# A change to a kernel

A Trainium2 kernel in Tile. Each change is traced through the code before it is run; then its result is given, and at the end why.

## The inputs

From the reference program:

~~~python
D_MODEL = 1024
BATCH = 1
SEQ = 256
DEPTH = 2
DEC_BATCH = 8
DEC_SEQ = 1
PAST_LEN = 2048
PAGE_SIZE = 128
D_MIX = D_MODEL
SSD_W = D_MIX // 2
SSD_HEAD_DIM = 64
SSD_H = SSD_W // SSD_HEAD_DIM
SSD_N = 64
SSD_G = 2
SSD_CONV_W = 4
SSD_CONV_DIM = SSD_W + 2 * SSD_G * SSD_N
CHUNK = 128
RWKV_W = D_MIX // 4
RWKV_N = 64
RWKV_H = RWKV_W // RWKV_N
W_LORA = 32
A_LORA = 32
G_LORA = 64
RWKV_FEAT = 3 * RWKV_W + W_LORA + A_LORA + G_LORA
RWKV_GN_EPS = RWKV_N * 1e-5
GLA_W = D_MIX - SSD_W - RWKV_W
GLA_H = 4
GLA_DV = GLA_W // GLA_H
GLA_DK = GLA_DV // 2
GK_LORA = 16
GATE_NORMALIZER = 16.0
IN_SIZES = (SSD_W, SSD_CONV_DIM, SSD_H, RWKV_FEAT, GLA_H * GLA_DK, GLA_H * GLA_DK, GLA_W, GK_LORA, GLA_W)
IN_DIM = SSD_W + SSD_CONV_DIM + SSD_H + RWKV_FEAT + 2 * GLA_H * GLA_DK + GLA_W + GK_LORA + GLA_W
F_DENSE = ((8 * D_MODEL // 3 + 127) // 128) * 128
N_EXPERTS = 8
TOP_K = 2
F_EXPERT = D_MODEL
N_DENSE = (DEPTH + 1) // 2
N_MOE = DEPTH // 2
LN_EPS = 1e-5
RMS_EPS = 1e-6
~~~

The reference program's inputs, by name, type and shape:

~~~text
x_prompt: float32 [1, 256, 1024]
x_sample: float32 [8, 1, 1024]
c_prompt: float32 [1, 1024]
c_sample: float32 [8, 1024]
state_ssd: float32 [2, 8, 8, 64, 64]
state_ssd_conv: float32 [2, 8, 3, 768]
state_rwkv: float32 [2, 8, 4, 64, 64]
state_rwkv_shift: float32 [2, 8, 896]
state_gla: float32 [2, 8, 4, 32, 64]
w_ada: float32 [2, 1024, 6144]
b_ada: float32 [2, 6144]
w_in: float32 [2, 1024, 2968]
w_out: float32 [2, 1024, 1024]
ssd_conv_w: float32 [2, 4, 768]
ssd_conv_b: float32 [2, 768]
ssd_dt_bias: float32 [2, 8]
ssd_a_log: float32 [2, 8]
ssd_d: float32 [2, 8]
ssd_norm_g: float32 [2, 512]
rwkv_mu: float32 [2, 896]
rwkv_w0: float32 [2, 256]
rwkv_w2: float32 [2, 32, 256]
rwkv_a0: float32 [2, 256]
rwkv_a2: float32 [2, 32, 256]
rwkv_g2: float32 [2, 64, 256]
rwkv_k_k: float32 [2, 256]
rwkv_k_a: float32 [2, 256]
rwkv_r_k: float32 [2, 4, 64]
rwkv_ln_g: float32 [2, 256]
rwkv_ln_b: float32 [2, 256]
gla_w_gk2: float32 [2, 16, 128]
gla_b_gk: float32 [2, 128]
gla_norm_g: float32 [2, 64]
ln_mix_g: float32 [2, 1024]
ln_mix_b: float32 [2, 1024]
ln_ffn_g: float32 [2, 1024]
ln_ffn_b: float32 [2, 1024]
ffn_w_gate: float32 [1, 1024, 2816]
ffn_w_up: float32 [1, 1024, 2816]
ffn_w_down: float32 [1, 2816, 1024]
moe_router: float32 [1, 1024, 8]
moe_w_gate: float32 [1, 8, 1024, 1024]
moe_w_up: float32 [1, 8, 1024, 1024]
moe_w_down: float32 [1, 8, 1024, 1024]
~~~

## The kernel

This version passes the check below. Parts that the changes do not touch are left out, as marked.

~~~python
import numpy as np
import concourse.bass as bass
import concourse.tile as tile
from concourse import mybir
F32 = mybir.dt.float32
F32R = mybir.dt.float32r
U32 = mybir.dt.uint32
AF = mybir.ActivationFunctionType
OP = mybir.AluOpType
AX = mybir.AxisListType
PSUM = bass.MemoryType.PSUM
L, D, T, NB = 2, 1024, 256, 8
TT = T + NB
ALPHA = (2.0 * L) ** 0.25
FD, NE, FE = 2816, 8, 1024
NFD = FD // 128
RW0 = 1288
IN_TILES = (
    [[(RW0 + 768, 128)], [(1280, 8), (None, 24), (2696, 16)]]
    + [[(RW0 + c, 128)] for c in (256, 384, 0, 128, 512, 640)]
    + [[(512 + c, 128)] for c in range(0, 768, 128)]
    + [[(2184 + c, 128)] for c in range(0, 512, 128)]
    + [[(c, 128)] for c in range(0, 512, 128)]
    + [[(2712 + c, 128)] for c in range(0, 256, 128)])
PCOLS = {}
_at = 0
for _n, _w in [("b_ada", 48), ("lnm_g", 8), ("lnm_b", 8), ("lnf_g", 8), ("lnf_b", 8),
               ("conv_w", 24), ("conv_b", 6), ("norm_g", 4), ("ssd_d", 4), ("mu", 7),
               ("w0", 2), ("a0", 2), ("kk", 2), ("ka", 2), ("rk", 2), ("rlg", 2), ("rlb", 2),
               ("bgk", 1), ("glag", 1), ("dtb", 1), ("alog", 1),
               ("lora", 256), ("gk2", 128)]:
    PCOLS[_n] = (_at, _w)
    _at += _w
NP_ = _at
LV = (64, 32, 16, 8, 4, 2, 1)
CCOLS = {}
_at = 0
for _n, _w in [("ident", 128), ("blk", 128), ("mrw", 256), ("lt", 7 * 128), ("lm1", 128),
               ("causal", 128), ("ids", 64),
               ("lsc", 2), ("scn", 256), ("iota", 128)]:
    CCOLS[_n] = (_at, _w)
    _at += _w
NC_ = _at
def _constants():
    c = np.zeros((128, NC_), np.float32)
    i = np.arange(128)
    p, f = i[:, None], i[None, :]
    def put(name, a):
        o, w = CCOLS[name]
        c[: a.shape[0], o:o + w] = a.reshape(a.shape[0], w)
    put("ident", (p == f).astype(np.float32))
    put("blk", (p // 64 == f // 64).astype(np.float32))
    same = p // 64 == f // 64
    put("mrw", np.stack([same & (p < f), same & (p <= f)], 1).astype(np.float32))
    lt = [(p // (2 * b) == f // (2 * b)) & (p // b % 2 == 0) & (f // b % 2 == 1) for b in LV]
    put("lt", np.stack(lt, 1).astype(np.float32))
    put("lm1", lt[-1].T.astype(np.float32))
    put("causal", (p <= f).astype(np.float32))
    put("ids", (p % 64 == np.arange(64)[None, :]).astype(np.float32))
    lsc = np.where(p < 32, 1.0, np.where(p < 64, 0.0, 0.5))
    put("iota", np.broadcast_to(f, (128, 128)).astype(np.float32))
    put("lsc", np.concatenate([lsc, lsc], 1).astype(np.float32))
    put("scn", np.broadcast_to((np.arange(256) % 64 != 0).astype(np.float32), (128, 256)))
    return c
def _ft(v):
    v = np.asarray(v)
    v = v.reshape(v.shape[:-1] + (v.shape[-1] // 128, 128))
    return np.moveaxis(v, -1, 0)
def _pack(i):
# ... lines 70 to 74 left out
    cc = np.concatenate([i["c_prompt"], i["c_sample"]], 0)
# ... lines 76 to 81 left out
        at = 0
        for src, n in parts:
# ... lines 84 to 92 left out
    par = np.zeros((L, 128, NP_), f)
    def put(name, a):
        o, n = PCOLS[name]
        par[:, :, o:o + n] = np.moveaxis(a, 0, 1).reshape(L, 128, n)
# ... lines 97 to 129 left out
OUTS = {
# ... lines 131 to 135 left out
def _unpack(r):
# ... lines 137 to 149 left out
    return tuple(np.ascontiguousarray(a) for a in (
        y[:T][None], y[T:][:, None], p_ssd, p_conv, p_rwkv, p_shift, p_gla,
        o_ssd, o_conv, o_rwkv, o_shift, o_gla))
T2 = {"r": "sg ai gate k r v cs E1 E2 sq kk b k2 ka o ab xt x akt rbt rkt az bk nav q1 ah al hth htl xg",
      "d": "hh hl cv qk gv zs yh yl ea ath atl hk", "a": "adae"}
T1 = {"r": "lm le rt vt st gt vb", "d": "raw xb fs sq", "t": "w ends ee geg ed sm da dx ys rs8 lgt mx mf mi t8 posr cslot"}
TP = {"a": "ada adat", "d": "pj op fg fd eg0 ed",
      "r": "lo kn gr pa pb z p1 p2 p3 pn pr ph pg pc po sr sro gm gv gb fu eg1 ht sc"}
N2 = {"r": 22, "d": 16, "s": 10, "a": 1}
N1 = {"r": 6, "d": 3, "s": 14, "t": 16}
NP = {"a": 1, "d": 2, "r": 3, "s": 2}
def tag(table, name):
    for t, names in table.items():
        if name in names.split():
            return t
    return "s"
class Net:
    def __init__(self, nc, tc, I, O, stack):
        self.nc, self.tc, self.I, self.O = nc, tc, I, O
        p = lambda name, bufs, **k: stack.enter_context(tc.tile_pool(name=name, bufs=bufs, **k))
        self.cp = p("const", 1)
# ... lines 171 to 174 left out
        self.bp = p("big", 1)
        self.p2 = {t: p("f2" + t, n) for t, n in N2.items()}
        self.p1 = {t: p("f1" + t, n) for t, n in N1.items()}
# ... lines 178 to 183 left out
    def act(self, out, in_, func=AF.Copy, bias=0.0, scale=1.0):
        need = {AF.Exp: "natural_log_exp_and_others", AF.Ln: "natural_log_exp_and_others",
                AF.Silu: "silu_and_others", AF.Tanh: "silu_and_others"}.get(func)
        if need is not None and need != self.setname:
            pre = self.nc.scalar.preload_act_table_set(need)
            for a in self.acts:
                self.order(pre, a)
            self.acts, self.setname, self.pre = [], need, pre
        r = self.nc.scalar.activation(out, in_, func, bias=bias, scale=scale)
        if need is not None:
            self.order(r, self.pre)
            self.acts.append(r)
        return r
    def order(self, late, early):
        e = early.ins if hasattr(early, "ins") else early
        q = late.ins if hasattr(late, "ins") else late
        self.tc.add_manual_dep(q, e.name, mybir.DependencyInfo(
            mybir.DependencyClass.NoSync, mybir.DependencyReason.DATA), reason="table")
    def tt(self, out, a, b, op, e=None):
        return (e or self.nc.vector).tensor_tensor(out, a, b, op=op)
    def mul(self, out, a, b, e=None):
        return self.tt(out, a, b, OP.mult, e)
    def add(self, out, a, b, e=None):
        return self.tt(out, a, b, OP.add, e)
    def sub(self, out, a, b, e=None):
        return self.tt(out, a, b, OP.subtract, e)
    def ts(self, out, a, s1, op0, s2=None, op1=None, e=None):
        k = {} if op1 is None else {"op1": op1}
        return (e or self.nc.vector).tensor_scalar(out, a, s1, s2, op0=op0, **k)
    def stt(self, out, a, s, op0, b, op1):
        return self.nc.vector.scalar_tensor_tensor(out, a, s, b, op0=op0, op1=op1)
    def mm(self, out, lhsT, rhs, start=True, stop=True):
        return self.nc.tensor.matmul(out, lhsT, rhs, start=start, stop=stop)
    def f2(self, name, shape=None, dt=F32):
        self.n += 1
        t = tag(T2, name)
        return self.p2[t].tile(shape or [128, 2, TT], dt, tag="f2" + t, name=f"{name}_{self.n}")
    def f1(self, name, shape=None, dt=F32):
        self.n += 1
        t = tag(T1, name)
        return self.p1[t].tile(shape or [128, TT], dt, tag="f1" + t, name=f"{name}_{self.n}")
    def ps(self, name, shape=None):
        self.n += 1
        t = tag(TP, name)
        return self.pp[t].tile(shape or [128, 512], F32, tag="ps" + t, name=f"{name}_{self.n}")
    def tr(self, out, in_):
        k = in_.shape[0]
        return self.nc.tensor.transpose(out, in_, self.ident[:k, :k])
    def P(self, l, name, sl=slice(None)):
        o, w = PCOLS[name]
        return self.par[:, l, o:o + w][:, sl]
    def C(self, name):
        o, w = CCOLS[name]
        return self.cst[:, o:o + w]
    def block(self, src, n=1024):
        self.n += 1
        w = self.wp.tile([128, 1024], F32, tag="w", name=f"w_{self.n}")
        self.nc.sync.dma_start(w[:, :n], src)
        hi = self.hp.tile([128, 1024], F32R, tag="h", name=f"wh_{self.n}")
        lo = self.lp.tile([128, 1024], F32R, tag="l", name=f"wl_{self.n}")
        self.act(hi[:, :n], w[:, :n])
        self.sub(lo[:, :n], w[:, :n], hi[:, :n].bitcast(F32))
        return hi[:, :n], lo[:, :n]
    def mm3(self, ps, wh, wl, xh, xl, start, stop):
        self.mm(ps, wh, xh, start, False)
        self.mm(ps, wh, xl, False, False)
        self.mm(ps, wl, xh, False, stop)
    def split(self, hi, lo, x):
        self.act(hi, x)
        self.sub(lo, x, hi.bitcast(F32))
    def setup(self):
        nc, cp, I = self.nc, self.cp, self.I
        cs = cp.tile([128, 8, 9], F32, name="c_in")
        nc.scalar.dma_start(cs, I["c"])
        self.par = cp.tile([128, L, NP_], F32, name="par")
        nc.scalar.dma_start(self.par, I["par"].rearrange("l p n -> p l n"))
        self.cst = cp.tile([128, NC_], F32, name="cst")
        nc.scalar.dma_start(self.cst, I["cst"])
        self.x = self.bp.tile([128, 8, TT], F32, name="x")
        nc.scalar.dma_start(self.x, I["x"])
        self.ident = self.C("ident")
        self.onem = cp.tile([128, 128], F32, name="onem")
        nc.gpsimd.memset(self.onem, 1.0 / D)
        self.ones = cp.tile([128, 128], F32, name="ones")
        nc.gpsimd.memset(self.ones, 1.0)
        self.eps = cp.tile([128, 4], F32, name="eps")
        for k, v in enumerate((1e-5 / ALPHA ** 2, 1e-6, 64e-5, 1e-12)):
            nc.gpsimd.memset(self.eps[:, k:k + 1], v)
        self.half = cp.tile([128, L, 4], F32, name="half")
        o = PCOLS["w0"][0]
        self.ts(self.half, self.par[:, :, o:o + 4], 0.5, OP.mult)
        self.omu = cp.tile([128, L, 7], F32, name="omu")
        o = PCOLS["mu"][0]
        self.ts(self.omu, self.par[:, :, o:o + 7], -1.0, OP.mult, 1.0, OP.add)
        self.A = cp.tile([8, L], F32, name="A")
        for l in range(L):
            self.act(self.A[:, l:l + 1], self.P(l, "alog")[:8], AF.Exp)
        self.ts(self.A, self.A, -1.0, OP.mult)
        self.bada = cp.tile([128, L, 48], F32, name="bada")
        for j in range(6):
            self.ts(self.bada[:, :, j * 8:j * 8 + 8], self.par[:, :, j * 8:j * 8 + 8],
                    0.0 if j % 3 == 0 else 1.0, OP.add)
        self.mod = cp.tile([128, L, 6, 8, 9], F32, name="mod")
        e = cp.tile([128, 8, 9], F32, name="ce")
        self.act(e, cs, AF.Exp, scale=-1.0)
        self.ts(e, e, 1.0, OP.add)
        nc.vector.reciprocal(e, e)
        self.sc = cp.tile([128, 8, 32], F32, name="sc")
        nc.gpsimd.memset(self.sc, 0.0)
        self.mul(self.sc[:, :, :9], cs, e)
    def ada(self, l, j):
        for n in range(2):
            ps = self.ps("ada")
            for kq in range(4):
                self.n += 1
                w = self.ap.tile([128, 1024], F32, tag="wa", name=f"wa_{self.n}")
                self.nc.sync.dma_start(w, self.I["wada"][l, (j * 2 + n) * 4 + kq])
                for kc in range(2):
                    k = kq * 2 + kc
                    q = slice(k % 4 * 32, k % 4 * 32 + 32)
                    self.mm(ps[q], self.sc[:, k], w[:, kc * 512:kc * 512 + 512], k < 4, k >= 4)
            ev = self.f2("adae", [128, 512])
            self.act(ev, ps)
            pt = self.ps("adat", [128, 4, 4, 32])
            for c in range(4):
                self.tr(pt[:, c].rearrange("p a b -> p (a b)"), ev[:, c * 128:c * 128 + 128])
            m = self.mod[:, l, j, n * 4:n * 4 + 4, :]
            self.nc.vector.tensor_reduce(m, pt[:, :, :, :9].rearrange("p c h b -> p c b h"), axis=AX.X, op=OP.add)
            b = self.bada[:, l, j * 8 + n * 4:j * 8 + n * 4 + 4]
            self.add(m, m, b[:, :, None].to_broadcast([128, 4, 9]))
            if j % 3 == 2:
                self.ts(m, m, 1.0 / ALPHA, OP.mult)
    def modulate(self, l, j, keep=False):
        hs = []
        sh, sc = self.mod[:, l, j], self.mod[:, l, j + 1]
        for k in range(0, 8, 2):
            h = self.f2("hk" if keep else "h")
            for q in range(2):
                self.act(h[:, q, :T], self.x[:, k + q, :T], AF.Identity,
                         scale=sc[:, k + q, 0:1], bias=sh[:, k + q, 0:1])
            self.mul(h[:, :, T:], self.x[:, k:k + 2, T:], sc[:, k:k + 2, 1:])
            self.add(h[:, :, T:], h[:, :, T:], sh[:, k:k + 2, 1:])
            if keep:
                hs.append(h)
            else:
                hs.append((self.f2("hh", dt=F32R), self.f2("hl", dt=F32R)))
                self.split(hs[-1][0], hs[-1][1], h)
        return hs
    def stats(self):
        return self.ps("mu"), self.ps("e2")
    def residual(self, l, j, d, ps, st, last=True):
        g = self.mod[:, l, j, d]
        x = self.x[:, d]
        t = self.f1("rs8", [128, NB])
        self.mul(t[:, :NB], ps[:, T:TT], g[:, 1:])
        self.stt(x[:, :T], ps[:, :T], g[:, 0:1], OP.mult, x[:, :T], OP.add)
        self.add(x[:, T:], x[:, T:], t[:, :NB])
        if last:
            self.stat(d, st)
    def stat(self, d, st):
        x = self.x[:, d]
        sq = self.f1("sq")
        self.act(sq, x, AF.Square)
        self.mm(st[0][:, :TT], self.onem, x, start=d == 0, stop=d == 7)
        self.mm(st[1][:, :TT], self.onem, sq, start=d == 0, stop=d == 7)
    def rsqrt(self, out, in_, eps, scale=1.0):
        self.act(out, in_, AF.Ln, bias=eps, scale=scale)
        self.act(out, out, AF.Exp, scale=-0.5)
    def norm(self, l, st, g, b, out=None):
        mu = self.f2("mu2")
# ... lines 354 to 357 left out
        for k in range(0, 8, 2):
# ... lines 359 to 365 left out
            if out is not None:
                self.nc.sync.dma_start(out[:, k:k + 2], x)
    def tile_mm(self, ps, hi, lo, hs, ks=range(8)):
        ks = list(ks)
        for i, k in enumerate(ks):
            fs = slice(k * 128, k * 128 + 128)
            xh, xl = hs[k // 2]
            self.mm3(ps, hi[:, fs], lo[:, fs], xh[:, k % 2], xl[:, k % 2], i == 0, i == len(ks) - 1)
    def out_proj(self, l, y):
        st = self.stats()
        for d in range(8):
            hi, lo = self.block(self.I["wout"][l, d])
            ps = self.ps("op")[:, :TT]
            self.tile_mm(ps, hi, lo, y, (4, 5, 6, 7, 0, 1, 2, 3))
            self.residual(l, 2, d, ps, st)
        self.norm(l, st, self.P(l, "lnm_g"), self.P(l, "lnm_b"))
    def ffn(self, l, h):
        a = []
        for f in range(NFD):
            pg, pu = self.ps("fg")[:, :TT], self.ps("fu")[:, :TT]
            for m, ps in ((0, pg), (1, pu)):
                hi, lo = self.block(self.I["ffgu"][f, m])
                self.tile_mm(ps, hi, lo, h)
            if f % 2 == 0:
                a.append((self.f2("ah", dt=F32R), self.f2("al", dt=F32R)))
            s = self.f1("fs")
            self.act(s, pg, AF.Silu)
            self.mul(s, s, pu)
            self.split(a[-1][0][:, f % 2], a[-1][1][:, f % 2], s)
        st = self.stats()
        for d in range(8):
            ps = self.ps("fd")[:, :TT]
            for k0, n in ((0, 8), (8, 8), (16, 6)):
                hi, lo = self.block(self.I["ffd"][d][:, k0 * 128:(k0 + n) * 128], n * 128)
                for k in range(n):
                    f, fs = k0 + k, slice(k * 128, k * 128 + 128)
                    xh, xl = a[f // 2]
                    self.mm3(ps, hi[:, fs], lo[:, fs], xh[:, f % 2], xl[:, f % 2], f == 0, f == NFD - 1)
            self.residual(l, 5, d, ps, st)
        self.norm(l, st, self.P(l, "lnf_g"), self.P(l, "lnf_b"))
    def proj(self, l, i, h):
        hi, lo = self.block(self.I["win"][l, i])
        ps = self.ps("pj")[:, :TT]
        self.tile_mm(ps, hi, lo, h)
        return ps
    def mixer(self, l, h):
        nc = self.nc
        s_shift = self.cp.tile([128, 7, NB], F32, tag="sshift", name=f"sshift_{l}")
        nc.gpsimd.dma_start(s_shift, self.I["s_shift"][l])
        sho = self.cp.tile([128, 7, 9], F32, tag="sho", name=f"sho_{l}")
        mu, omu = self.P(l, "mu"), self.omu[:, l]
        def shifted(i, j, m):
            ps = self.proj(l, i, h)
            raw = self.f1("raw", [128, 1 + TT])
            nc.gpsimd.memset(raw[:, 0:1], 0.0)
            self.act(raw[:, 1:], ps)
            self.act(m, ps, scale=omu[:, j:j + 1])
            self.stt(m[:, :T], raw[:, :T], mu[:, j:j + 1], OP.mult, m[:, :T], OP.add)
            self.stt(m[:, T:], s_shift[:, j], mu[:, j:j + 1], OP.mult, m[:, T:], OP.add)
            nc.gpsimd.tensor_copy(sho[:, j], raw[:, T:T + 9])
        lm, e = self.f1("lm"), self.f1("le")
# ... lines 427 to 429 left out
        self.act(e, lm, AF.Tanh, scale=self.C("lsc")[:, 0:1])
# ... lines 431 to 433 left out
        sg, ai, gate = self.f2("sg"), self.f2("ai"), self.f2("gate")
        for r0, r1, dst, o in ((0, 32, sg, 0), (32, 64, ai, 2), (64, 128, gate, None)):
            for q in range(2):
                ps = self.ps("lo")[:, :TT]
# ... lines 438 to 447 left out
        R = self.rwkv_prep(l, k, sg, ai)
# ... lines 449 to 453 left out
        S = self.ssd_prep(l, dg)
        G = self.gla_prep(l, dg)
        o = self.rwkv(l, R, r, v)
        xc = self.conv(l, h)
        qk, gv = self.f2("qk"), self.f2("gv")
        for q in range(2):
            self.act(qk[:, q], self.proj(l, 14 + q, h), scale=32 ** -0.5 if q == 0 else 1.0)
        for q in range(2):
            self.act(gv[:, q], self.proj(l, 16 + q, h))
        z = []
        for p_ in range(3):
            t = self.f2("zs")
            for q in range(2):
                self.act(t[:, q], self.proj(l, 18 + 2 * p_ + q, h), AF.Silu)
            z.append(t)
        y = self.ssd(l, S, xc)
        og = self.gla(l, G, qk, gv)
        self.rwkv_out(l, R, o, r, v, gate)
        self.gla_out(l, og, z[2])
        st = self.ps("ssq")[:, :TT]
        for p_ in range(2):
# ... lines 475 to 497 left out
        cs = self.f2("cs", S2)
# ... lines 499 to 506 left out
        self.act(ee, ends, AF.Exp, scale=-CW)
        self.act(E1, cs, AF.Exp, scale=-CW)
        self.act(E2, cs, AF.Exp, scale=CW)
        self.sub(s3, cs, s3)
        self.act(s3, s3, AF.Exp, scale=-CW)
        self.sub(c4, ends[:, :, None].to_broadcast([128, 8, 64]), c4)
        self.act(cs, cs, AF.Exp, scale=-CW)
# ... lines 514 to 516 left out
            ps = self.ps("kn")[:, :TT]
# ... lines 518 to 532 left out
    def rwkv(self, l, R, r, v):
        nc = self.nc
        blk, ident, ids = self.C("blk"), self.ident, self.C("ids")
# ... lines 536 to 539 left out
        lt = self.C("lt").rearrange("p (b f) -> p b f", b=7)
        mrw = self.C("mrw").rearrange("p (b f) -> p b f", b=2)
        S4 = [128, 4, 128]
        def bc(a):
            return a[:, None, :].to_broadcast(S4)
# ... lines 545 to 548 left out
            def gram(a, cs_, take):
                for hp in range(2):
                    ba = hp * 64
                    ps = self.ps("gr", [128, len(cs_), 2, 128])
                    for i, c in enumerate(cs_):
                        for hc in range(2):
                            self.mm(ps[:, i, hc], a[ba:ba + 64, hc, sl], c[ba:ba + 64, hc, sl])
                    take(slice(2 * hp, 2 * hp + 2), ps)
            def b2(a):
                return a[:, None, :].to_broadcast([128, 2, 128])
            ab, xt, x = self.f2("ab", S4), self.f2("xt", S4), self.f2("x", S4)
            akt, rbt, rkt = self.f2("akt", S4), self.f2("rbt", S4), self.f2("rkt", S4)
            def t_be(us, ps):
                self.mul(xt[:, us], ps[:, 0], b2(lt[:, 6]))
                self.mul(rbt[:, us], ps[:, 1], b2(mrw[:, 1]))
            def t_ka(us, ps):
                self.mul(akt[:, us], ps[:, 0], b2(mrw[:, 0]))
                self.mul(rkt[:, us], ps[:, 1], b2(mrw[:, 1]))
            gram(be, (al, rh), t_be)
            self.sub(xt, bc(ident), xt)
            def t_al(us, ps):
                self.act(ab[:, us], ps[:, 0])
                self.mul(x[:, us], ps[:, 0], b2(self.C("lm1")))
            gram(al, (be,), t_al)
            self.sub(x, bc(ident), x)
            pa = self.ps("pa", S4)
# ... lines 575 to 581 left out
            pb = self.ps("pb", S4)
# ... lines 583 to 592 left out
                p1 = self.ps("p1", S4)
# ... lines 594 to 597 left out
                p2 = self.ps("p2", S4)
# ... lines 599 to 601 left out
                    p3 = self.ps("p3", S4)
# ... lines 603 to 607 left out
            pn = self.ps("pn", S4)
# ... lines 609 to 611 left out
            pr = self.ps("pr", [128, 2, 128])
# ... lines 613 to 622 left out
                ph = self.ps("ph", [128, 2, 64])
                if not first:
                    pg = self.ps("pg", [128, 2, 64])
# ... lines 626 to 637 left out
                    pc = self.ps("pc", [128, 2, 64])
# ... lines 639 to 642 left out
            po = self.ps("po", [128, 2, 128])
# ... lines 644 to 654 left out
        def row(a, b0):
            return a.rearrange("p h b -> p b h")[:, b0:b0 + 4, :, None].to_broadcast([128, 4, 2, 64])
        ps_o = self.ps("sro", [128, 2, NB])
# ... lines 658 to 666 left out
            ps = self.ps("sr", SB)
# ... lines 668 to 677 left out
        return o
    def rwkv_out(self, l, R, o, r, v, gate):
        blk, k2 = self.C("blk"), R["k2"]
        rlg, rlb, rkp = self.P(l, "rlg"), self.P(l, "rlb"), self.P(l, "rk")
        t, rs = self.f2("gn"), self.f2("gr")
        for q in range(2):
            ps = self.ps("gm")[:, :TT]
            self.mm(ps, blk, o[:, q])
            self.stt(o[:, q], ps, -1.0 / 64, OP.mult, o[:, q], OP.add)
            self.act(t[:, q], o[:, q], AF.Square)
            p2 = self.ps("gv")[:, :TT]
            self.mm(p2, blk, t[:, q])
            self.rsqrt(rs[:, q], p2, self.eps[:, 2:3], scale=1.0 / 64)
            self.stt(t[:, q], r[:, q], rkp[:, q:q + 1], OP.mult, k2[:, q], OP.mult)
            p3 = self.ps("gb")[:, :TT]
            self.mm(p3, blk, t[:, q])
            self.mul(t[:, q], p3, v[:, q])
        self.mul(o, o, rs)
        for q in range(2):
            self.ts(o[:, q], o[:, q], rlg[:, q:q + 1], OP.mult, rlb[:, q:q + 1], OP.add)
        self.add(o, o, t)
        self.mul(o, o, gate)
    def gla_prep(self, l, dg):
        nc = self.nc
        bgk = self.P(l, "bgk")
        ps = self.ps("gk")[:, :TT]
# ... lines 704 to 707 left out
        self.act(t, t, AF.Exp, scale=-1.0)
# ... lines 709 to 711 left out
        one = self.ones
# ... lines 713 to 725 left out
        ke, ec = self.f1("gke", [128, 2, 128]), self.f1("gec", [128, 2, 128])
        self.sub(ke, cg[:, :, 127:128].to_broadcast([128, 2, 128]), cg)
        self.act(ke, ke, AF.Exp, scale=1.0 / 16)
        self.act(ec, cg, AF.Exp, scale=1.0 / 16)
        eg = self.f1("geg", [128, NB])
        self.act(eg, g[:, T:], AF.Exp, scale=1.0 / 16)
        return es, ke, ec, eg
    def gla(self, l, G, qk, gv):
        nc = self.nc
        es, ke, ec, eg = G
        lt = self.C("lt").rearrange("p (b f) -> p b f", b=7)
        sc = [self.f1("gsc", [128, 2, 128]) for _ in range(4)]
        for li in range(-1, 7):
            src = qk
            if li >= 0:
                src = self.f2("gqk", [128, 2, 256])
                self.mul(src, qk[:, :, :T], es[li][:, None, :].to_broadcast([128, 2, 256]))
            for hh in range(4):
                ps = self.ps("gg", [128, 2, 128])
                hr = slice(hh * 32, hh * 32 + 32)
                for c in range(2):
                    cc = slice(c * 128, c * 128 + 128)
                    self.mm(ps[:, c], src[hr, 1, cc], src[hr, 0, cc])
                S3 = [128, 2, 128]
                if li < 0:
                    self.mul(sc[hh], ps, self.ident[:, None, :].to_broadcast(S3))
                else:
                    nc.vector.copy_predicated(sc[hh], lt[:, li][:, None, :].bitcast(U32).to_broadcast(S3), ps)
        self.mul(ke, ke, qk[:, 1, :T].rearrange("p (c t) -> p c t", c=2))
        qe = self.f1("gqe", [128, 128])
        self.mul(qe, qk[:, 0, 128:T], ec[:, 1])
        vt = self.f2("gvt", [128, 2, 256])
        kt = self.f1("gkt", [128, 2, 128])
        pv, pk = self.ps("gpv", [128, 2, 256]), self.ps("gpk", [128, 2, 128])
        for c in range(2):
            for hc in range(2):
                self.tr(pv[:, c, hc * 128:hc * 128 + 128], gv[:, hc, c * 128:c * 128 + 128])
            self.tr(pk[:, c], ke[:, c])
        self.act(vt, pv)
        self.act(kt, pk)
        s1 = self.f1("gs1", [128, 64])
        for c in range(2):
            ps = self.ps("gst", [128, 4, 64])
            self.mm(ps.rearrange("p a b -> p (a b)"), kt[:, c], vt[:, c])
            for hh in range(4):
                hr = slice(hh * 32, hh * 32 + 32)
                if c == 0:
                    self.act(s1[hr], ps[hr, hh])
                else:
                    self.stt(sf[hr], s1[hr], ec[hr, 1, 127:128], OP.mult, ps[hr, hh], OP.add)
            if c == 0:
                sf = self.f1("gsf", [128, 64])
        nc.gpsimd.dma_start(self.O["p_gla"][l], sf)
        o = self.f2("og")
        for hc in range(2):
            po = self.ps("gpo", [128, 2, 128])
            for hh in (2 * hc, 2 * hc + 1):
                ba = hh % 2 * 64
                for c in range(2):
                    p = po[ba:ba + 64, c]
                    self.mm(p, vt[:, c, hh * 64:hh * 64 + 64], sc[hh][:, c], True, c == 0)
                    if c == 1:
                        self.mm(p, s1[hh * 32:hh * 32 + 32], qe[hh * 32:hh * 32 + 32], False, True)
            self.act(o[:, hc, :T].rearrange("p (c t) -> p c t", c=2), po)
        SB = [128, NB, 64]
        s, u = self.f2("sgl", SB), self.f2("sgu", SB)
        nc.gpsimd.dma_start(s, self.I["s_gla"][l])
        vb = self.rows([gv[:, q, T:] for q in range(2)], "gvb")
        for hh in range(4):
            self.bcast(u[hh * 32:hh * 32 + 32], vb, hh * 64, 32, [[256, NB], [1, 64]])
        self.mul(s, s, eg[:, :, None].to_broadcast(SB))
        self.mul(u, u, qk[:, 1, T:, None].to_broadcast(SB))
        self.add(s, s, u)
        nc.gpsimd.dma_start(self.O["o_gla"][l], s)
        for hc in range(2):
            ps = self.ps("gso", [128, NB])
            for bb in range(NB):
                for hh in (2 * hc, 2 * hc + 1):
                    ba, hr = hh % 2 * 64, slice(hh * 32, hh * 32 + 32)
                    self.mm(ps[ba:ba + 64, bb:bb + 1], s[hr, bb], qk[hr, 0, T + bb:T + bb + 1])
            self.act(o[:, hc, T:], ps)
        return o
    def gla_out(self, l, o, z):
        sq, rs = self.f2("gsq"), self.f2("grs")
        self.act(sq, o, AF.Square)
        for q in range(2):
            ps = self.ps("gn")[:, :TT]
            self.mm(ps, self.C("blk"), sq[:, q])
            self.rsqrt(rs[:, q], ps, self.eps[:, 1:2], scale=1.0 / 64)
        self.stt(o, o, self.P(l, "glag"), OP.mult, rs, OP.mult)
        self.mul(o, o, z)
    def rows(self, cols, name):
        n = len(cols)
        ps = self.ps(name, [128, n, 128])
        for i, a in enumerate(cols):
            self.tr(ps[:NB, i], a)
        t = self.f1(name, [128, n, 128])
        self.act(t[:NB], ps[:NB])
        self.n += 1
        d = self.dp.tile([NB, n, 128], F32, name=f"{name}_d{self.n}")
        self.nc.gpsimd.dma_start(d, t[:NB])
        return d
    def bcast(self, out, d, off, n, dims):
        src = d[:]
        src = bass.AP(tensor=src.tensor, offset=src.offset + off, ap=[[0, n]] + dims)
        self.nc.gpsimd.dma_start(out, src)
    def ssd_prep(self, l, dg):
        nc = self.nc
        h8 = slice(0, 8)
        R = self.f1("ssdr", [128, T + 2 * NB])
        dt, da = self.f1("dt")[h8], self.f1("dta")[h8]
        ta = self.f1("ta")
        tk = self.f1("tk")
        nc.gpsimd.memset(tk, 0.0)
        cum = R[h8, :T]
        self.ts(da, dg[h8], self.P(l, "dtb")[h8], OP.add)
        self.act(ta[h8], da, AF.Abs)
        self.act(ta[h8], ta[h8], AF.Exp, scale=-1.0)
        self.act(ta[h8], ta[h8], AF.Ln, bias=1.0)
        self.stt(dt, da, 0.0, OP.max, ta[h8], OP.add)
        self.ts(da, dt, self.A[:, l:l + 1], OP.mult)
        for c in range(2):
            s_ = slice(c * 128, c * 128 + 128)
            nc.vector.tensor_tensor_scan(cum[:, s_], self.ones[h8], da[:, s_], 0.0, op0=OP.mult, op1=OP.add)
        nc.gpsimd.tensor_copy(R[h8, T:T + NB], dt[:, T:])
        nc.gpsimd.tensor_copy(R[h8, T + NB:], da[:, T:])
        DW = T + 2 * NB
        d = self.dp.tile([8, DW], F32, name=f"ssdd_{l}")
        nc.gpsimd.dma_start(d, R[h8])
        c2 = cum.rearrange("p (c t) -> p c t", c=2)
        self.sub(ta[h8, :T].rearrange("p (c t) -> p c t", c=2), c2[:, :, 127:128].to_broadcast([8, 2, 128]), c2)
        self.act(ta[h8, :T], ta[h8, :T], AF.Exp)
        nc.vector.tensor_copy(tk[h8, :T], dt[:, :T])
        nc.vector.tensor_copy(tk[32:40, :T], cum)
# ... lines 860 to 865 left out
        S4 = [128, 4, 128]
        sc, ce, ed = [], self.f2("ce", S4), self.f1("ed", [128, 4, 1])
# ... lines 868 to 879 left out
        sm = self.f1("sm", [128, 4, 2, NB])
# ... lines 881 to 885 left out
    def conv(self, l, h):
        nc = self.nc
        cw, cb = self.P(l, "conv_w").rearrange("p (t k) -> p t k", k=4), self.P(l, "conv_b")
        scv = self.cp.tile([128, 6, 3, NB], F32, tag="scv", name=f"scv_{l}")
        nc.sync.dma_start(scv, self.I["s_conv"][l])
        cvo = self.cp.tile([128, 6, 27], F32, tag="cvo", name=f"cvo_{l}")
        nc.gpsimd.tensor_copy(cvo[:, :, 3:19], scv[:, :, 1:].rearrange("p t k b -> p t (k b)"))
        xc = []
# ... lines 894 to 913 left out
    def ssd(self, l, S, xc):
        nc = self.nc
        sc, ce, ed, tt_, sm, da = S
        bcv = xc[2]
        B, Cc = bcv[:, 0], bcv[:, 1]
        S4 = [128, 4, 128]
        yo = [self.f2("sy"), self.f2("sy")]
        s1 = None
        self.mul(ce, ce, Cc[:, None, 128:T].to_broadcast(S4))
        for c in range(2):
# ... lines 924 to 943 left out
                py = self.ps("py", [128, 2, 128])
# ... lines 945 to 959 left out
            if c == 0:
                s1 = self.f1("s1", [128, 4, 64])
                self.act(s1, pst)
            else:
                s2 = self.f1("s2", [128, 4, 64])
                self.mul(s2, s1, ed.to_broadcast([128, 4, 64]))
                self.add(s2, s2, pst)
                nc.gpsimd.dma_start(self.O["p_ssd"][l], s2)
        dx = self.f1("dx", [128, 4, NB])
        for p_ in range(2):
            self.mul(dx[:, 2 * p_:2 * p_ + 2], sm[:, 2 * p_:2 * p_ + 2, 0], xc[p_][:, :, T:])
        ys = self.f1("ys", [128, NB, 4])
        bd = self.rows([B[:, T:], Cc[:, T:]], "bcr")
        SB = [128, 2, 4, 64]
        bx = None
        for i in range(4):
            bs = slice(2 * i, 2 * i + 2)
            if i % 2 == 0:
                bx = [self.f2("bx", [128, 4, 2, 64]) for _ in range(2)]
# ... lines 979 to 983 left out
            def row(a):
                return a.rearrange("p h b -> p b h")[:, bs, :, None].to_broadcast(SB)
# ... lines 986 to 991 left out
            for g in range(2):
                hs = slice(2 * g, 2 * g + 2)
                self.mul(t[:, :, hs], bx[1][:, br, g:g + 1].to_broadcast([128, 2, 2, 64]), s[:, :, hs])
            nc.vector.tensor_reduce(ys[:, bs], t, axis=AX.X, op=OP.add)
        for p_ in range(2):
            for q in range(2):
                t = 2 * p_ + q
                self.stt(yo[p_][:, q, T:], xc[p_][:, q, T:], self.P(l, "ssd_d")[:, t:t + 1], OP.mult,
                         ys[:, :, t], OP.add)
        return yo
    def run(self):
        self.setup()
        self.ada(0, 0)
        self.ada(0, 1)
        for l in range(L):
            h = self.modulate(l, 0)
            y = self.mixer(l, h)
            for j in range(2, 6):
                self.ada(l, j)
            if l == 0:
                self.ada(1, 0)
                self.ada(1, 1)
            self.out_proj(l, y)
            if l == 0:
                self.ffn(l, self.modulate(l, 3))
            else:
                self.moe(l, self.modulate(l, 3, keep=True))
    def moe(self, l, h):
        nc = self.nc
        toks = ((0, 128), (128, 128), (256, 8))
        rt = self.cp.tile([128, 8, NE], F32, name="router")
        nc.sync.dma_start(rt, self.I["router"])
        lg = self.f1("lgt", [128, 3, NE])
        nc.gpsimd.memset(lg, 0.0)
# ... lines 1026 to 1044 left out
        mask, comb, pos = (self.cp.tile(S8, F32, name=n) for n in ("mask", "comb", "pos"))
# ... lines 1046 to 1054 left out
        before = self.f1("before", [128, 128])
# ... lines 1056 to 1064 left out
                ps = self.ps("ht", [128, 4, 128])
# ... lines 1066 to 1071 left out
        ps = self.ps("cnt", [128, NE])
        for t, (t0, n) in enumerate(toks):
            self.mm(ps, self.ones[:n], mask[:n, t], t == 0, t == 2)
        cnt = self.cp.tile([128, 1], F32, name="cnt")
        nc.vector.tensor_reduce(cnt, ps, axis=AX.X, op=OP.max)
        cnti = self.cp.tile([128, 1], mybir.dt.int32, name="cnti")
# ... lines 1078 to 1089 left out
    def finish(self, l, st):
        self.norm(l, st, self.P(l, "lnf_g"), self.P(l, "lnf_b"), out=self.O["y"])
    def experts(self, l, r, last):
        nc, io = self.nc, self.C("iota")
        toks, mask, comb, pos, hth, htl = self.routed
# ... lines 1095 to 1100 left out
        for pr in range(4):
# ... lines 1102 to 1108 left out
            pc = self.ps("cs", [128, 2])
# ... lines 1110 to 1164 left out
                ps = self.ps("sc")[:, :TT]
# ... lines 1166 to 1169 left out
        return st
    def expert_mm(self, ps, lhs, ws):
        for k in range(8):
            xh, xl = lhs(k)
            hi, lo = ws[k // 2]
            w = slice(k % 2 * 512, k % 2 * 512 + 512)
            self.mm(ps, xh, hi[:, w], k == 0, False)
            self.mm(ps, xh, lo[:, w], False, False)
            self.mm(ps, xl, hi[:, w], False, k == 7)
def build(nc, tc, I, O):
    from contextlib import ExitStack
    with ExitStack() as stack:
        n = Net(nc, tc, I, O, stack)
        n.run()
INS = ("c", "par", "cst", "x", "wada", "win", "wout", "ffgu", "ffd", "moe", "router",
       "s_shift", "s_conv", "s_ssd", "s_rwkv", "s_gla")
def kernel(**inputs):
    import concourse.bacc as bacc
    from concourse.bass_utils import run_bass_kernel_spmd
    packed = _pack({k: np.asarray(v) for k, v in inputs.items()})
    nc = bacc.Bacc("TRN2", target_bir_lowering=False, num_devices=1)
    I = {k: nc.dram_tensor("in_" + k, packed[k].shape, F32, kind="ExternalInput").ap() for k in INS}
    O = {k: nc.dram_tensor("out_" + k, s, F32, kind="ExternalOutput").ap() for k, s in OUTS.items()}
    with tile.TileContext(nc) as tc:
        build(nc, tc, I, O)
    r = run_bass_kernel_spmd(nc, [{"in_" + k: packed[k] for k in INS}], core_ids=[0])
    return _unpack({k: r.results[0]["out_" + k] for k in OUTS})
~~~

## The check

Each version is built for the chip and then run in the instruction-level simulator with its race detector on. The run must end, and the outputs must be finite and agree with the reference within bounds. A version can fail by a data race, a semaphore race, a deadlock, NaN or inf, wrong values, a read of memory that it has not written, or a refusal by the build. The simulator fills memory that was never written with NaN and refuses most reads of bytes that still belong to an earlier tile. Tile gives a tile its slot at its first write; tiles of one tag take their slots in the order in which the code first writes them, while other ready work may be reordered; a deadlock over slots is found when the kernel is built.

## Change 1, to the kernel above

~~~diff
--- before.py
+++ after.py
@@ -36,7 +36,7 @@
 CCOLS = {}
 _at = 0
 for _n, _w in [("ident", 128), ("blk", 128), ("mrw", 256), ("lt", 7 * 128), ("lm1", 128),
-               ("causal", 128), ("ids", 64),
+               ("causal", 128), ("ids", 64), ("ltd", 192),
                ("lsc", 2), ("scn", 256), ("iota", 128)]:
     CCOLS[_n] = (_at, _w)
     _at += _w
@@ -54,6 +54,10 @@
     put("mrw", np.stack([same & (p < f), same & (p <= f)], 1).astype(np.float32))
     lt = [(p // (2 * b) == f // (2 * b)) & (p // b % 2 == 0) & (f // b % 2 == 1) for b in LV]
     put("lt", np.stack(lt, 1).astype(np.float32))
+    q = np.arange(32)[None, :]
+    p32 = p % 32
+    ltd = [(p32 // (2 * b) == q // (2 * b)) & (p32 // b % 2 == 0) & (q // b % 2 == 1) for b in LV[2:]] + [p32 == q]
+    put("ltd", np.stack(ltd, 1).astype(np.float32))
     put("lm1", lt[-1].T.astype(np.float32))
     put("causal", (p <= f).astype(np.float32))
     put("ids", (p % 64 == np.arange(64)[None, :]).astype(np.float32))
@@ -231,10 +235,10 @@
         return self.nc.tensor.transpose(out, in_, self.ident[:k, :k])
     def P(self, l, name, sl=slice(None)):
         o, w = PCOLS[name]
-        return self.par[:, l, o:o + w][:, sl]
+        return self.par[:, l, o - 48:o - 48 + w][:, sl]
     def C(self, name):
         o, w = CCOLS[name]
-        return self.cst[:, o:o + w]
+        return self.cst[:, o - 128:o - 128 + w]
     def block(self, src, n=1024):
         self.n += 1
         w = self.wp.tile([128, 1024], F32, tag="w", name=f"w_{self.n}")
@@ -255,13 +259,10 @@
         nc, cp, I = self.nc, self.cp, self.I
         cs = cp.tile([128, 8, 9], F32, name="c_in")
         nc.scalar.dma_start(cs, I["c"])
-        self.par = cp.tile([128, L, NP_], F32, name="par")
-        nc.scalar.dma_start(self.par, I["par"].rearrange("l p n -> p l n"))
-        self.cst = cp.tile([128, NC_], F32, name="cst")
-        nc.scalar.dma_start(self.cst, I["cst"])
-        self.x = self.bp.tile([128, 8, TT], F32, name="x")
-        nc.scalar.dma_start(self.x, I["x"])
-        self.ident = self.C("ident")
+        self.bada = cp.tile([128, L, 48], F32, name="bada")
+        nc.scalar.dma_start(self.bada, I["par"][:, :, :48].rearrange("l p n -> p l n"))
+        self.ident = cp.tile([128, 128], F32, name="ident")
+        nc.scalar.dma_start(self.ident, I["cst"][:, :128])
         self.onem = cp.tile([128, 128], F32, name="onem")
         nc.gpsimd.memset(self.onem, 1.0 / D)
         self.ones = cp.tile([128, 128], F32, name="ones")
@@ -269,39 +270,47 @@
         self.eps = cp.tile([128, 4], F32, name="eps")
         for k, v in enumerate((1e-5 / ALPHA ** 2, 1e-6, 64e-5, 1e-12)):
             nc.gpsimd.memset(self.eps[:, k:k + 1], v)
+        for j in (1, 2, 4, 5):
+            b = self.bada[:, :, j * 8:j * 8 + 8]
+            self.ts(b, b, 1.0, OP.add)
+        self.mod = cp.tile([128, L, 6, 8, 9], F32, name="mod")
+        self.sc = cp.tile([128, 8, 32], F32, name="sc")
+        nc.gpsimd.memset(self.sc, 0.0)
+        self.act(self.sc[:, :, :9], cs, AF.Silu)
+    def setup2(self):
+        nc, cp, I = self.nc, self.cp, self.I
+        self.x = self.bp.tile([128, 8, TT], F32, name="x")
+        nc.sync.dma_start(self.x, I["x"])
+        self.par = cp.tile([128, L, NP_ - 48], F32, name="par")
+        nc.scalar.dma_start(self.par, I["par"][:, :, 48:].rearrange("l p n -> p l n"))
+        self.cst = cp.tile([128, NC_ - 128], F32, name="cst")
+        nc.scalar.dma_start(self.cst, I["cst"][:, 128:])
+        self.ltd = self.C("ltd").rearrange("p (b f) -> p b f", b=6)
         self.half = cp.tile([128, L, 4], F32, name="half")
-        o = PCOLS["w0"][0]
+        o = PCOLS["w0"][0] - 48
         self.ts(self.half, self.par[:, :, o:o + 4], 0.5, OP.mult)
         self.omu = cp.tile([128, L, 7], F32, name="omu")
-        o = PCOLS["mu"][0]
+        o = PCOLS["mu"][0] - 48
         self.ts(self.omu, self.par[:, :, o:o + 7], -1.0, OP.mult, 1.0, OP.add)
         self.A = cp.tile([8, L], F32, name="A")
-        for l in range(L):
-            self.act(self.A[:, l:l + 1], self.P(l, "alog")[:8], AF.Exp)
-        self.ts(self.A, self.A, -1.0, OP.mult)
-        self.bada = cp.tile([128, L, 48], F32, name="bada")
-        for j in range(6):
-            self.ts(self.bada[:, :, j * 8:j * 8 + 8], self.par[:, :, j * 8:j * 8 + 8],
-                    0.0 if j % 3 == 0 else 1.0, OP.add)
-        self.mod = cp.tile([128, L, 6, 8, 9], F32, name="mod")
-        e = cp.tile([128, 8, 9], F32, name="ce")
-        self.act(e, cs, AF.Exp, scale=-1.0)
-        self.ts(e, e, 1.0, OP.add)
-        nc.vector.reciprocal(e, e)
-        self.sc = cp.tile([128, 8, 32], F32, name="sc")
-        nc.gpsimd.memset(self.sc, 0.0)
-        self.mul(self.sc[:, :, :9], cs, e)
-    def ada(self, l, j):
-        for n in range(2):
+    def ada(self, l, j, n, first=False):
+        if True:
             ps = self.ps("ada")
             for kq in range(4):
                 self.n += 1
-                w = self.ap.tile([128, 1024], F32, tag="wa", name=f"wa_{self.n}")
-                self.nc.sync.dma_start(w, self.I["wada"][l, (j * 2 + n) * 4 + kq])
+                src = self.I["wada"][l, (j * 2 + n) * 4 + kq]
+                if first:
+                    ws = [self.f2("k", [128, 512]) for _ in range(2)]
+                    for kc in range(2):
+                        self.nc.sync.dma_start(ws[kc], src[:, kc * 512:kc * 512 + 512])
+                else:
+                    w = self.ap.tile([128, 1024], F32, tag="wa", name=f"wa_{self.n}")
+                    self.nc.sync.dma_start(w, src)
+                    ws = [w[:, :512], w[:, 512:]]
                 for kc in range(2):
                     k = kq * 2 + kc
                     q = slice(k % 4 * 32, k % 4 * 32 + 32)
-                    self.mm(ps[q], self.sc[:, k], w[:, kc * 512:kc * 512 + 512], k < 4, k >= 4)
+                    self.mm(ps[q], self.sc[:, k], ws[kc], k < 4, k >= 4)
             ev = self.f2("adae", [128, 512])
             self.act(ev, ps)
             pt = self.ps("adat", [128, 4, 4, 32])
@@ -313,6 +322,10 @@
             self.add(m, m, b[:, :, None].to_broadcast([128, 4, 9]))
             if j % 3 == 2:
                 self.ts(m, m, 1.0 / ALPHA, OP.mult)
+    def fill(self, n=1):
+        for _ in range(n):
+            if self.todo:
+                self.ada(*self.todo.pop(0))
     def modulate(self, l, j, keep=False):
         hs = []
         sh, sc = self.mod[:, l, j], self.mod[:, l, j + 1]
@@ -407,6 +420,8 @@
         hi, lo = self.block(self.I["win"][l, i])
         ps = self.ps("pj")[:, :TT]
         self.tile_mm(ps, hi, lo, h)
+        if i >= 8:
+            self.fill()
         return ps
     def mixer(self, l, h):
         nc = self.nc
@@ -466,9 +481,11 @@
             for q in range(2):
                 self.act(t[:, q], self.proj(l, 18 + 2 * p_ + q, h), AF.Silu)
             z.append(t)
+        self.rwkv_out(l, R, o, r, v, gate)
         y = self.ssd(l, S, xc)
         og = self.gla(l, G, qk, gv)
-        self.rwkv_out(l, R, o, r, v, gate)
+        self.ssd_step(l, S, xc, y)
+        self.gla_step(l, G, qk, gv, og)
         self.gla_out(l, og, z[2])
         st = self.ps("ssq")[:, :TT]
         for p_ in range(2):
@@ -734,23 +751,46 @@
         nc = self.nc
         es, ke, ec, eg = G
         lt = self.C("lt").rearrange("p (b f) -> p b f", b=7)
-        sc = [self.f1("gsc", [128, 2, 128]) for _ in range(4)]
-        for li in range(-1, 7):
+        sc = [self.f2("gsc", [128, 2, 2, 128]) for _ in range(2)]
+        d = [self.f1("gd", [128, 2, 2, 32]) for _ in range(2)]
+        for p in range(2):
+            nc.gpsimd.memset(sc[p], 0.0)
+        S4 = [128, 2, 2, 32]
+        def block_scores(src, blocks, n):
+            ps = [self.ps("gg", [128, 2, 2, n]) for _ in range(2)]
+            for hh in range(4):
+                hr = slice(hh * 32, hh * 32 + 32)
+                for c in range(2):
+                    for j, i in blocks:
+                        self.mm(ps[hh % 2][j:j + n, hh // 2, c], src[hr, 1, c * 128 + j:c * 128 + j + n],
+                                src[hr, 0, c * 128 + i:c * 128 + i + n])
+            return ps
+        def mask(m):
+            return m.to_broadcast(S4)
+        lm = self.ltd
+        for li in (2, 3, 4, 5, 6, -1, 0, 1):
             src = qk
             if li >= 0:
                 src = self.f2("gqk", [128, 2, 256])
                 self.mul(src, qk[:, :, :T], es[li][:, None, :].to_broadcast([128, 2, 256]))
-            for hh in range(4):
-                ps = self.ps("gg", [128, 2, 128])
-                hr = slice(hh * 32, hh * 32 + 32)
-                for c in range(2):
-                    cc = slice(c * 128, c * 128 + 128)
-                    self.mm(ps[:, c], src[hr, 1, cc], src[hr, 0, cc])
-                S3 = [128, 2, 128]
-                if li < 0:
-                    self.mul(sc[hh], ps, self.ident[:, None, :].to_broadcast(S3))
+            if li in (0, 1):
+                n = LV[li]
+                ps = block_scores(src, [(j, j + n) for j in range(0, 128, 2 * n)], n)
+                for p in range(2):
+                    for j in range(0, 128, 2 * n):
+                        self.act(sc[p][j:j + n, :, :, j + n:j + 2 * n], ps[p][j:j + n])
+                continue
+            ps = block_scores(src, [(j, j) for j in range(0, 128, 32)], 32)
+            m = lm[:, li - 2 if li >= 0 else 5, None, None, :]
+            for p in range(2):
+                if li == 2:
+                    self.mul(d[p], ps[p], mask(m))
                 else:
-                    nc.vector.copy_predicated(sc[hh], lt[:, li][:, None, :].bitcast(U32).to_broadcast(S3), ps)
+                    nc.vector.copy_predicated(d[p], mask(m.bitcast(U32)), ps[p])
+            if li == -1:
+                for p in range(2):
+                    for j in range(0, 128, 32):
+                        self.act(sc[p][j:j + 32, :, :, j:j + 32], d[p][j:j + 32])
         self.mul(ke, ke, qk[:, 1, :T].rearrange("p (c t) -> p c t", c=2))
         qe = self.f1("gqe", [128, 128])
         self.mul(qe, qk[:, 0, 128:T], ec[:, 1])
@@ -783,10 +823,14 @@
                 ba = hh % 2 * 64
                 for c in range(2):
                     p = po[ba:ba + 64, c]
-                    self.mm(p, vt[:, c, hh * 64:hh * 64 + 64], sc[hh][:, c], True, c == 0)
+                    self.mm(p, vt[:, c, hh * 64:hh * 64 + 64], sc[hh % 2][:, hh // 2, c], True, c == 0)
                     if c == 1:
                         self.mm(p, s1[hh * 32:hh * 32 + 32], qe[hh * 32:hh * 32 + 32], False, True)
             self.act(o[:, hc, :T].rearrange("p (c t) -> p c t", c=2), po)
+        return o
+    def gla_step(self, l, G, qk, gv, o):
+        nc = self.nc
+        eg = G[3]
         SB = [128, NB, 64]
         s, u = self.f2("sgl", SB), self.f2("sgu", SB)
         nc.gpsimd.dma_start(s, self.I["s_gla"][l])
@@ -804,7 +848,6 @@
                     ba, hr = hh % 2 * 64, slice(hh * 32, hh * 32 + 32)
                     self.mm(ps[ba:ba + 64, bb:bb + 1], s[hr, bb], qk[hr, 0, T + bb:T + bb + 1])
             self.act(o[:, hc, T:], ps)
-        return o
     def gla_out(self, l, o, z):
         sq, rs = self.f2("gsq"), self.f2("grs")
         self.act(sq, o, AF.Square)
@@ -843,7 +886,8 @@
         self.act(ta[h8], ta[h8], AF.Exp, scale=-1.0)
         self.act(ta[h8], ta[h8], AF.Ln, bias=1.0)
         self.stt(dt, da, 0.0, OP.max, ta[h8], OP.add)
-        self.ts(da, dt, self.A[:, l:l + 1], OP.mult)
+        self.act(self.A[:, l:l + 1], self.P(l, "alog")[h8], AF.Exp)
+        self.ts(da, dt, self.A[:, l:l + 1], OP.mult, -1.0, OP.mult)
         for c in range(2):
             s_ = slice(c * 128, c * 128 + 128)
             nc.vector.tensor_tensor_scan(cum[:, s_], self.ones[h8], da[:, s_], 0.0, op0=OP.mult, op1=OP.add)
@@ -965,6 +1009,11 @@
                 self.mul(s2, s1, ed.to_broadcast([128, 4, 64]))
                 self.add(s2, s2, pst)
                 nc.gpsimd.dma_start(self.O["p_ssd"][l], s2)
+        return yo
+    def ssd_step(self, l, S, xc, yo):
+        nc = self.nc
+        sm, da = S[4:]
+        B, Cc = xc[2][:, 0], xc[2][:, 1]
         dx = self.f1("dx", [128, 4, NB])
         for p_ in range(2):
             self.mul(dx[:, 2 * p_:2 * p_ + 2], sm[:, 2 * p_:2 * p_ + 2, 0], xc[p_][:, :, T:])
@@ -998,19 +1047,18 @@
                 t = 2 * p_ + q
                 self.stt(yo[p_][:, q, T:], xc[p_][:, q, T:], self.P(l, "ssd_d")[:, t:t + 1], OP.mult,
                          ys[:, :, t], OP.add)
-        return yo
     def run(self):
         self.setup()
-        self.ada(0, 0)
-        self.ada(0, 1)
+        for n in range(4):
+            self.ada(0, n // 2, n % 2, True)
+        self.setup2()
         for l in range(L):
+            self.todo = [(l, j, n) for j in range(2, 6) for n in range(2)]
+            if l == 0:
+                self.todo += [(1, j, n) for j in range(2) for n in range(2)]
             h = self.modulate(l, 0)
             y = self.mixer(l, h)
-            for j in range(2, 6):
-                self.ada(l, j)
-            if l == 0:
-                self.ada(1, 0)
-                self.ada(1, 1)
+            self.fill(99)
             self.out_proj(l, y)
             if l == 0:
                 self.ffn(l, self.modulate(l, 3))
~~~

### Trace

1. The hunks, in the diff's order.
- `CCOLS` and `_constants`: new `ltd`, 192 columns, six 32-wide masks.
- `P` and `C`: offsets drop by 48 and 128.
- `setup`/`setup2`: `bada` and `ident` get their own DMAs, `sc` comes from `AF.Silu`, and `x`, `par`, `cst` load later. `A` is only allocated.
- `ada`: one `n` per call; `first` takes `f2("k")` tiles (tag `f2r`, 22 slots). `fill` pops `self.todo`.
- `proj`: calls `fill()` for `i >= 8`, touching PSUM tags `psa` (1 slot) and `psd` (2 slots).
- `mixer`: `rwkv_out` moves ahead; `ssd_step` and `gla_step` are split off.
- `gla`: `sc` moves to tag `f2s` (10 slots), `d` is new in `f1s` (14 slots), `block_scores` writes two `gg` tiles (tag `pss`, 2 slots).
- `ssd_prep`: writes `A` per layer.
- `run`: four first `ada` calls, `setup2`, the `todo` list, `fill(99)`.

2. Offsets. `b_ada` holds columns 0..47 of `par` and `ident` columns 0..127 of `cst`, so every other name shifts correctly. Does anything still ask for `C("ident")` or `P(l, "b_ada")`? No printed line does; `rwkv` and `tr` use `self.ident`. Parts of `rwkv`, `moe` and `experts` are left out. `bada` gains 1.0 for j = 1, 2, 4, 5, matching the old `j % 3` rule. `Exp` followed by `OP.mult, -1.0, OP.mult` gives the old `da`, and `A[:, l]` is written one line before its read.

3. First `ada` calls. Four calls × four `kq` × two tiles give 32 tiles of 2048 bytes per partition over 22 slots; the slot is already at least 2 × 264 × 4 = 2112 bytes. Tile 23 needs tile 1's slot, whose only reader is a matmul of call 0, which depends on `sc` alone. `modulate(0, 0)` reads `mod[:, 0, 0]` and `mod[:, 0, 1]`, both written by n = 0..3, and `x` from `setup2`.

4. `fill` inside `proj`. Tiles 8..23 give 16 calls against 12 items in layer 0 and 8 in layer 1, and `fill(99)` precedes `out_proj`, which reads `mod[:, l, 2]`. Can the single `psa` slot lock? `ps` is last read by `self.act(ev, ps)`, then `pt` takes the slot and `tensor_reduce` frees it; neither depends on the open `pj` tile, which sits in tag `psd`. Table sets are unaffected, since `ada` issues only Copy activations.

5. Mask and shapes. `LV[2:]` is 16, 8, 4, 2, 1, so index `li - 2` runs 0..4 and index 5 is the diagonal. These masks are disjoint inside a 32-block. `li == 2` writes all of `d[p]` through `self.mul`, and `ps[p]` is fully written, since j = 0, 32, 64, 96 covers 128 partitions and `hh // 2`, `c` cover 128 columns. For li = 0, n = 64, the block (0, 64) writes and reads partitions 0..63. For li = 1, the blocks (0, 32) and (64, 96) are read as written. The remaining lower triangle is the `memset` zero. Head hh is read as `sc[hh % 2][:, hh // 2, c]`, the index it was written under. Accumulation bits play no part, as every matmul of `block_scores` has `start=True, stop=True`.

6. Row tiles and banks in `block_scores`. The operands are `src[hr, ...]` with `hr = slice(hh * 32, hh * 32 + 32)`, so the row tile is 32·hh. The target is `ps[hh % 2]`:
- hh = 0, rows 0..31, writes `ps[0]` columns 0..63.
- hh = 1, rows 32..63, writes `ps[1]`.
- hh = 2, rows 64..95, writes `ps[0]` columns 64..127, on the same quadrants as hh = 0.
- hh = 3, rows 96..127, writes `ps[1]`.

The old loop drew a fresh `gg` tile per head, so each tile saw one row tile. Now each bank receives two. The Trainium skill, "PSUM — Partial Sum Buffer", states that different row tiles must not access one bank at the same time, that software must synchronise them, and that such a pair of one tiling mode on one bank × quadrant raises the collision error.

7. Does anything order hh = 0 against hh = 2? The columns are disjoint, so there is no data dependency, and Tile gives two TensorE instructions queue order only. No read of `ps[0]` falls between them, because the `mul` or `copy_predicated` follows `return ps`. What lies between is hh = 1: eight matmuls at li = 2, four at li = 1, and only two at li = 0. The Trainium skill, "TensorE: Matmul & The Clock Gate", states that matmuls start and end in program order, but that those on distinct row groups run concurrently, starting about 4 ns apart. End order does not make hh = 0 finish before hh = 2 starts. At li = 0 the sequence on quadrants 0 and 1 is rows 0, 0, 32, 32, 64, 64, so a row-0 write and a row-64 write to `ps[0]` can be in flight together.

8. Does the unchanged code contradict step 7? In `po`, the 128-row matmul and the `s1` matmul hit one bank; they overlap in array rows and write the same bytes, but they run in different tiling modes (128 rows against 32). In `gso`, the two heads use `ba` = 0 and 64, which are different quadrants. `gram` allocates a tile per `hp`. Each of these separates row tiles by tile, quadrant or tiling mode; `block_scores` separates heads 0 and 2 only by an intervening row tile. Whether the race detector counts an intervening matmul on a third row tile as separation, the Trainium skill does not say.

9. Slots of `f2s`. Live at `gla` are the two `sy` tiles (now held until `ssd_step`), two `gsc`, a `gqk`, later `gvt` and `og`, and perhaps `es`, whose allocation lines are left out. `ce` is last read in `ssd`, and `gn`, `gr` are freed earlier by the moved `rwkv_out`. The two `bx` pairs now come after `og`, with `sy`, `sy`, `og` live: about seven with the step's temporaries. The printed tiles stay under ten, but `es` prevents a total. `f1s` drops four `gsc` and gains two `gd`. The `pss` pair needs both slots and is freed by VectorE or ScalarE reads that need no further `pss` tile.

10. Space and operands. `cst` and `ident` together grow by 192 × 4 = 768 bytes; `par` loses 384 and `e` 288 bytes. `copy_predicated` keeps one PSUM input with all operands at partition 0, and the `act` copies start at 0, 32, 64 or 96.

11. Weighing. Values, indices and first writes hold on the printed lines. A slot deadlock in `f2s` is possible but rests on unseen tiles. The fault shown by printed lines is step 7: two row tiles write one bank × quadrant of a `gg` tile with no wait between them, first at li = 2 of layer 0 and with the narrowest gap at li = 0. The forecast is a PSUM bank conflict; a pass would need the hh = 1 matmuls to count as separation.

Verdict before the run: it fails with a data race (chance of passing: 36 in 100).

### Result

The version failed with a data race.

~~~text
PsumBankConflict: PSUM bank conflict (core 0): PE WRITE(gg_442_2399) and the earlier PE WRITE(gg_442_2399) both use PSUM bank 7, partitions 0-31, and nothing orders them: the earlier instruction is PE instruction #1132 and engine PE is only synchronized with PE instructions through #1125. PSUM collision: two Tensor Engine matmuls from different row tiles (stationary operands at SBUF partitions 0 and 64, tiling mode 32x32) write the same PSUM bank quadrant (partitions 0-31 and 0-31) without ordering. The PE array runs different row tiles of one tiling mode concurrently; on trn2 this is NRT error 1004 (PSUM_COLLISION) at 4 or more fp32 columns per matmul and silently wrong sums at 1-2 columns.
Prior Instruction I-2405 :  PE Matmult out=[dt.float32@gg_442_2399_set+32:[[128, 32], [1, 32]]] in=[dt.float32@gqk_441_2397_set+128:[[512, 32], [1, 32]], dt.float32@gqk_441_2397_set+384:[[512, 32], [1, 32]]] start_tensor_calc=True stop_tensor_calc=True tile_size=(32, 32) tile_position=(0, 0) 
Current Instruction I-2417 :  PE Matmult out=[dt.float32@gg_442_2399_set+64:[[128, 32], [1, 32]]] in=[dt.float32@gqk_441_2397_set+32768:[[512, 32], [1, 32]], dt.float32@gqk_441_2397_set+33024:[[512, 32], [1, 32]]] start_tensor_calc=True stop_tensor_calc=True tile_size=(32, 32) tile_position=(64, 0) 
~~~

## Trying a fix

Steps 6 and 7 found this fault. I-2405 is head 0 (row tile 0), I-2417 head 2 (row tile 64); both write `gg_442_2399`, bank 7, partitions 0-31. The set-off line is `self.mm(ps[hh % 2]...)`. A repair must give every head its own `gg` tile, read before its slot is reused.

~~~diff
--- before.py
+++ after.py
@@ -756,16 +756,16 @@
         for p in range(2):
             nc.gpsimd.memset(sc[p], 0.0)
-        S4 = [128, 2, 2, 32]
+        S3 = [128, 2, 32]
         def block_scores(src, blocks, n):
-            ps = [self.ps("gg", [128, 2, 2, n]) for _ in range(2)]
             for hh in range(4):
+                ps = self.ps("gg", [128, 2, n])
                 hr = slice(hh * 32, hh * 32 + 32)
                 for c in range(2):
                     for j, i in blocks:
-                        self.mm(ps[hh % 2][j:j + n, hh // 2, c], src[hr, 1, c * 128 + j:c * 128 + j + n],
+                        self.mm(ps[j:j + n, c], src[hr, 1, c * 128 + j:c * 128 + j + n],
                                 src[hr, 0, c * 128 + i:c * 128 + i + n])
-            return ps
+                yield hh, ps
         def mask(m):
-            return m.to_broadcast(S4)
+            return m.to_broadcast(S3)
         lm = self.ltd
         for li in (2, 3, 4, 5, 6, -1, 0, 1):
@@ -776,16 +776,15 @@
             if li in (0, 1):
                 n = LV[li]
-                ps = block_scores(src, [(j, j + n) for j in range(0, 128, 2 * n)], n)
-                for p in range(2):
+                for hh, ps in block_scores(src, [(j, j + n) for j in range(0, 128, 2 * n)], n):
                     for j in range(0, 128, 2 * n):
-                        self.act(sc[p][j:j + n, :, :, j + n:j + 2 * n], ps[p][j:j + n])
+                        self.act(sc[hh % 2][j:j + n, hh // 2, :, j + n:j + 2 * n], ps[j:j + n])
                 continue
-            ps = block_scores(src, [(j, j) for j in range(0, 128, 32)], 32)
-            m = lm[:, li - 2 if li >= 0 else 5, None, None, :]
-            for p in range(2):
+            m = lm[:, li - 2 if li >= 0 else 5, None, :]
+            for hh, ps in block_scores(src, [(j, j) for j in range(0, 128, 32)], 32):
+                dh = d[hh % 2][:, hh // 2]
                 if li == 2:
-                    self.mul(d[p], ps[p], mask(m))
+                    self.mul(dh, ps, mask(m))
                 else:
-                    nc.vector.copy_predicated(d[p], mask(m.bitcast(U32)), ps[p])
+                    nc.vector.copy_predicated(dh, mask(m.bitcast(U32)), ps)
             if li == -1:
                 for p in range(2):
~~~

Each `gg` tile now takes one row tile. With two `pss` slots, head 2's matmuls wait for the VectorE or ScalarE reads of head 0's tile, which wait for head 0's matmuls; heads 1 and 3 likewise. The generator places each read before the next tile, so no slot deadlock arises here. Both halves of `d` are written at `li == 2`. SBUF space is unchanged. The remaining risk is a hidden later fault, or an `es` overflow times a zero mask. Chance of passing: 82 in 100.

The patched version passed the check.

The run confirms the cure: a `gg` tile now holds one row tile, and its slot is reused only after its reads; no chip ran it. The patch gives up packing two heads per tile: four reads or masks of PSUM per level instead of two, and eight instead of four at `li` 1. "must give every head its own `gg` tile" is too strong: a wait would also do. The `es` overflow was a guess at left-out lines; the passing run showed none.

## Why change 1 failed

The rule is in the message and on the page that step 6 names: different row tiles of one tiling mode writing one bank × quadrant collide unless synchronised. At 32 fp32 columns a chip would raise error 1004 if the writes overlap; the eleven matmuls between the two named separate them only by timing (not run). Before the change each head drew its own tile, `self.ps("gg", [128, 2, 128])`, and a reused slot waited for the earlier tile's readers.

The trace in hindsight. Steps 6 and 7 decided it. Step 6's column ranges hold for n = 32 only; at li = 0 they are 0..127 and 128..255, still disjoint. In step 8, `s1[hh * 32:hh * 32 + 32]` uses 32 rows that lie inside the other matmul's 128, as stated; what separates the two is their tiling mode, not this overlap. The result settles step 8's doubt: for the checker, head 1's eight matmuls are no ordering. Step 9 rested on left-out lines (`es`), as did step 2's search for `C("ident")`. The `f2s` deadlock is excluded, since the failing version was built and run; the patched version also keeps two `gsc` tiles. The 36 given to a pass was too high for two unordered writes that step 7 had already found.

To carry over. When a change packs several matmul outputs into one PSUM tile, list for each matmul its operands' start partition and its output quadrant. Two row tiles of one tiling mode on one bank × quadrant need separate tiles, a wait or an explicit drain; for the checker, disjoint columns and intervening matmuls do not order them.
